# A change to a kernel

A Trainium2 kernel in Tile for eight cores. Each change is traced through the code before it is run; then its result is given, and at the end why.

## The inputs

From the reference program:

~~~python
D_MODEL = 1024
BATCH = 1
SEQ = 2048
DEPTH = 1
HEAD_DIM = 64
ATTN_WIDTH = D_MODEL // 2
CONV_WIDTH = D_MODEL // 4
POOL_WIDTH = D_MODEL // 4
MIX_WIDTH = ATTN_WIDTH + CONV_WIDTH + POOL_WIDTH
N_Q_HEADS = ATTN_WIDTH // HEAD_DIM
N_KV_HEADS = 2
KV_WIDTH = N_KV_HEADS * HEAD_DIM
CONV_K = 3
POOL_WINDOWS = (2, 4, 8, 16)
POOL_GROUP = POOL_WIDTH // len(POOL_WINDOWS)
IN_WIDTH = ATTN_WIDTH + 2 * KV_WIDTH + 3 * CONV_WIDTH + POOL_WIDTH
D_FF = 4 * D_MODEL
WINDOW = 128
BLOCK = 128
N_BUCKETS = 32
MAX_DISTANCE = 128
EPS = 1e-6
NEG = -1e30
kernel_name = "hymba_style_conv_swa_pool_hybrid"
_drawn_inputs = setup_float32
def setup_float32(seed: int = 0) -> dict:
    key = jax.random.key(0)
    ks = jax.random.split(key, 14)
    f32 = jnp.float32
    nrm = lambda k, shape, s: jax.random.normal(k, shape, f32) * s
    return {
        "x": nrm(ks[0], (BATCH, SEQ, D_MODEL), 1.0),
        "norm1": 1.0 + nrm(ks[1], (DEPTH, D_MODEL), 0.02),
        "w_in": nrm(ks[2], (DEPTH, D_MODEL, IN_WIDTH), D_MODEL ** -0.5),
        "conv_w": nrm(ks[3], (DEPTH, CONV_K, CONV_WIDTH), CONV_K ** -0.5),
        "sinks": nrm(ks[4], (DEPTH, N_Q_HEADS), 0.5),
        "pool_w": nrm(ks[5], (DEPTH, len(POOL_WINDOWS), POOL_GROUP, POOL_GROUP), POOL_GROUP ** -0.5),
        "pool_scale": 1.0 + nrm(ks[6], (DEPTH, POOL_WIDTH), 0.02),
        "w_out": nrm(ks[7], (DEPTH, MIX_WIDTH, D_MODEL), MIX_WIDTH ** -0.5),
        "norm2": 1.0 + nrm(ks[8], (DEPTH, D_MODEL), 0.02),
        "w1": nrm(ks[9], (DEPTH, D_MODEL, D_FF), D_MODEL ** -0.5),
        "w2": nrm(ks[10], (DEPTH, D_FF, D_MODEL), D_FF ** -0.5),
        "rel_bias": nrm(ks[11], (N_BUCKETS, N_Q_HEADS), 0.2),
        "final_norm": 1.0 + nrm(ks[12], (D_MODEL,), 0.02),
    }
def setup_float32(seed=0):
    import zlib
    import numpy as np
    out = dict(_drawn_inputs(seed))
    spreads = {}
    factors = {'norm1': 3.039,
     'sinks': 64.0,
     'pool_scale': 30.387,
     'norm2': 13.27,
     'rel_bias': 3.468,
     'final_norm': 8.313}
    for name, (base, spread) in spreads.items():
        noise = np.random.default_rng([zlib.crc32(name.encode()), seed]).standard_normal(out[name].shape)
        drawn = base * np.exp(spread * noise) if base else spread * noise
        out[name] = __import__('jax').numpy.asarray(drawn.astype(out[name].dtype))
    for name, factor in factors.items():
        out[name] = (out[name] * factor).astype(out[name].dtype)
    return out
def setup_inputs():
    return {k: jnp.asarray(v).astype(jnp.bfloat16) for k, v in setup_float32(0).items()}
~~~

## The kernel

This version passes the check below. Lines that stand in the diff are not repeated here, as marked.

~~~python
from contextlib import ExitStack
import ml_dtypes
import numpy as np
import concourse.bass as bass
import concourse.tile as tile
from concourse import mybir
BF = mybir.dt.bfloat16
F32 = mybir.dt.float32
ALU = mybir.AluOpType
ACT = mybir.ActivationFunctionType
AX = mybir.AxisListType
D = 1024
KT = 8
W_IN = 1792
DFF = 4096
FT = 32
EPS = 1e-6
NEG = -1e30
WINS = (2, 4, 8, 16)
def input_shard_spec():
    return {}
def _bucket(dist):
    n = np.maximum(dist, 0)
    nf = np.maximum(n, 1).astype(np.float32)
    large = 16 + (np.log(nf / np.float32(16)) / np.float32(np.log(8.0)) * np.float32(16)).astype(np.int32)
    large = np.minimum(large, 31)
    return np.where(n < 16, n, large)
def _consts():
    bf = ml_dtypes.bfloat16
    ident = np.eye(128, dtype=np.float32)
    flip = ident[::-1]
    pair = np.concatenate([np.concatenate([np.eye(64), np.eye(64)], 1)] * 2, 0).astype(np.float32)
    idj = np.concatenate([ident, flip], axis=1).astype(bf)
    i = np.arange(384)
    dist = 255 - i
    ok = (dist >= 0) & (dist < 128)
    onehot = np.zeros((33, 384), np.float32)
    b = _bucket(np.clip(dist, 0, 127))
    for c in range(384):
        if ok[c]:
            onehot[b[c], c] = 1.0
        else:
            onehot[32, c] = 1.0
    percore = np.zeros((8, 128, 40), np.float32)
    percore[1:, :, 0] = 1.0
    percore[0, :, 1] = NEG
    for blk in range(2):
        for half in range(2):
            w = WINS[blk * 2 + half]
            ps = slice(half * 64, half * 64 + 64)
            percore[:, ps, 2 + blk] = 1.0 / w
            for t in range(16):
                percore[:, ps, 4 + blk * 16 + t] = 1.0 / w
                percore[0, ps, 4 + blk * 16 + t] = 1.0 / min(t + 1, w)
    return idj, onehot.astype(bf), percore, pair
def kernel(tc: tile.TileContext, ins: dict, outs: list) -> None:
    nc = tc.nc
    idj_np, onehot_np, percore_np, pair_np = _consts()
    idj_d = nc.inline_tensor(idj_np, name="c_idj")
    oneh_d = nc.inline_tensor(onehot_np, name="c_onehot")
    pc_d = nc.inline_tensor(percore_np, name="c_percore")
    pair_d = nc.inline_tensor(pair_np, name="c_pair")
    x_d, out_d = ins["x"][0], outs[0][0]
    w_in = ins["w_in"][0]
    w_out = ins["w_out"][0]
    w1 = ins["w1"][0]
    w2 = ins["w2"][0]
    st = ExitStack()
    with st:
        wp = st.enter_context(tc.tile_pool(name="wst", bufs=9))
        pm = st.enter_context(tc.psum_pool(name="pmm", bufs=6))
        ptp = st.enter_context(tc.psum_pool(name="ptp", bufs=2))
        cpp = st.enter_context(tc.tile_pool(name="persist", bufs=1))
        est = ExitStack()
        cp = est.enter_context(tc.tile_pool(name="early", bufs=1))
        sp = est.enter_context(tc.tile_pool(name="work", bufs=2))
        dp = st.enter_context(tc.tile_pool(name="dscr", bufs=1, space=bass.MemoryType.DRAM))
        win = cp.tile([128, KT, W_IN], BF, name="win")
        w_in_r = w_in.rearrange("(k p) n -> p k n", p=128)
        def load_win(lo, hi):
            nc.sync.dma_start(out=win[:, :, lo:hi], in_=w_in_r[:, :, lo:hi])
        rb = cp.tile([33, 8], BF, name="rb")
        nc.vector.memset(rb[:], NEG)
        warm = cp.tile([128, 512], BF, name="warm")
        nc.vector.memset(warm[:], 0.0)
        epsc = cpp.tile([128, 1], F32, name="epsc")
        nc.vector.memset(epsc[:], EPS)
        ones32 = cp.tile([128, 128], F32, name="ones32")
# ... lines 89 to 104 stand in the diff
        flip = idj[:, 128:256]
        g1 = cp.tile([128, KT], BF, name="g1")
        nc.scalar.dma_start(out=g1[:], in_=ins["norm1"][0].rearrange("(k p) -> p k", p=128))
# ... lines 108 to 116 stand in the diff
        cw = cp.tile([128, 2, 3], BF, name="cw")
        for b in range(2):
            nc.sync.dma_start(
                out=cw[:, b, :], in_=ins["conv_w"][0].rearrange("k (b p) -> b p k", b=2)[b]
            )
        load_win(1024, 1280)
        load_win(1280, 1536)
        psl = cp.tile([128, 2], BF, name="psl")
        nc.sync.dma_start(out=psl[:], in_=ins["pool_scale"][0].rearrange("(b p) -> p b", b=2))
        for h in range(2):
            nc.sync.dma_start(
                out=pw[h * 64:h * 64 + 64, :, h * 64:h * 64 + 64],
# ... lines 129 to 159 stand in the diff
        for c in range(8):
# ... lines 161 to 202 stand in the diff
        nc.vector.tensor_tensor(out=rs3[:, 0:1], in0=rs3[:, 0:1], in1=pc[:, 0:1], op=ALU.mult)
        dex = cp.tile([128, 1], F32, name="dex")
        nc.scalar.activation(dex[:], epsc[:], ACT.Exp)
        dg = cp.tile([128, 3, 128], F32, name="dg")
        for b in range(3):
            nc.vector.tensor_scalar(out=dg[:, b, :], in0=ident, scalar1=rs3[:, b:b + 1], scalar2=None, op0=ALU.mult)
        def proj(cols, t0, t1):
            ps = pm.tile([128, t1 - t0], F32, name="mm")
            for k in range(KT):
                nc.tensor.matmul(ps[:], lhsT=win[:, k, cols], rhs=hT[:, k, t0:t1], start=k == 0, stop=k == KT - 1)
            return ps
        psk = proj(slice(512, 640), 0, 384)
        psv = pm.tile([128, 3, 128], F32, name="mm")
        for b in range(3):
            for k in range(KT):
                nc.tensor.matmul(psv[:, b, :], lhsT=hT[:, k, b * 128:b * 128 + 128], rhs=win[:, k, 640:768],
# ... lines 219 to 228 stand in the diff
        nc.vector.tensor_tensor(out=kTn[:], in0=psk[:], in1=rrow[:], op=ALU.mult)
        kTs = cp.tile([128, 384], BF, name="kTs")
        nc.scalar.activation(kTs[64:128, :], kTn[0:64, :], ACT.Copy)
        nc.vector.tensor_copy(out=kTs[0:64, :], in_=kTn[64:128, :])
        kTt = ((kTn, kTs), (kTs, kTn))
        v = cp.tile([128, 3, 128], BF, name="v")
        for b in range(3):
            nc.scalar.activation(v[:, b, :], psv[:, b, :], ACT.Copy, scale=rs3[:, b:b + 1])
        qT = cp.tile([128, 4, 256], BF, name="qT")
        for g2_ in range(2):
            psq = pm.tile([128, 2, 256], F32, name="mm")
            for gi in range(2):
                g = g2_ * 2 + gi
                for k in range(KT):
                    nc.tensor.matmul(psq[:, gi, :], lhsT=win[:, k, g * 128:g * 128 + 128], rhs=hT[:, k, 128:384],
                                     start=k == 0, stop=k == KT - 1)
            nc.vector.tensor_tensor(out=qT[:, g2_ * 2:g2_ * 2 + 2, :], in0=psq[:],
                                    in1=rrow8[:].unsqueeze(1).to_broadcast([128, 2, 256]), op=ALU.mult)
        mixT = cp.tile([128, KT, 256], BF, name="mixT")
        mx = [cp.tile([128, 8], F32, name=f"mx{b}") for b in range(2)]
        sm = [cp.tile([128, 8], F32, name=f"sm{b}") for b in range(2)]
        P = [cp.tile([128, 8, 256], BF, name=f"P{b}") for b in range(2)]
        tb0 = cp.tile([128, 8, 128], BF, name="tb0")
        nsink = cp.tile([128, 8], F32, name="nsink")
        sink32 = cp.tile([128, 8], F32, name="sink32")
        cw32 = cp.tile([128, 2, 3], F32, name="cw32")
        psl32 = cp.tile([128, 2], F32, name="psl32")
        banks, dgs, pTs, po = {}, {}, {}, {}
        def s_pe(b, kv):
            tv = tb[:].rearrange("p (k i r) j -> p k r i j", k=2, i=2)
            t0v = tb0[:].rearrange("p (k i r) j -> p k r i j", k=2, i=2)
            bk = [pm.tile([128, 2, 256], F32, name="mm") for _ in range(2)]
            for r in range(2):
                if b == 0:
                    nc.tensor.matmul(bk[r][:, :, 0:128], lhsT=flip, rhs=t0v[:, kv, r], start=True, stop=False,
                                     skip_group_check=True)
                    nc.tensor.matmul(bk[r][:, :, 128:256], lhsT=flip, rhs=tv[:, kv, r, :, 128:256], start=False,
                                     stop=False, skip_group_check=True)
                else:
                    nc.tensor.matmul(bk[r][:], lhsT=flip, rhs=tv[:, kv, r], start=True, stop=False,
                                     skip_group_check=True)
            for i in range(2):
                for r in range(2):
                    pr = slice(r * 64, r * 64 + 64)
                    nc.tensor.matmul(
                        bk[r][:, i, :], lhsT=qT[pr, kv * 2 + i, b * 128:b * 128 + 128],
                        rhs=kTt[kv][r][pr, b * 128:b * 128 + 256], start=False, stop=i == 1, skip_group_check=True,
                    )
            banks[b, kv] = bk
        def s_max(b, kv):
            hs = slice(kv * 4, kv * 4 + 4)
            for r in range(2):
                h0 = kv * 4 + r * 2
                nc.vector.tensor_reduce(out=mx[b][:, h0:h0 + 2], in_=banks[b, kv][r][:], axis=AX.X, op=ALU.max,
                                        negate=True)
                nc.vector.tensor_tensor(out=mx[b][:, h0:h0 + 2], in0=mx[b][:, h0:h0 + 2], in1=nsink[:, h0:h0 + 2],
                                        op=ALU.min)
        def s_exp(b, kv):
            for h in range(kv * 4, kv * 4 + 4):
                nc.scalar.activation(P[b][:, h, :], banks[b, kv][(h // 2) % 2][:, h % 2, :], ACT.Exp,
                                     bias=mx[b][:, h:h + 1], accum_out=sm[b][:, h:h + 1])
        es_t = {}
        def s_es(b, kv):
# ... lines 292 to 299 stand in the diff
            nc.vector.tensor_tensor(out=smv, in0=smv, in1=es_t[b, kv][:], op=ALU.add)
# ... lines 301 to 309 stand in the diff
            for j in range(2):
                pt = ptp.tile([128, 4, 128], F32, name="pt")
                for g in range(4):
                    nc.tensor.matmul(pt[:, g, :], lhsT=P[b][:, kv * 4 + g, j * 128:j * 128 + 128],
                                     rhs=dgs[b, kv][:, g], start=True, stop=True)
                if j == 0:
                    nc.vector.tensor_copy(out=pT[:, j], in_=pt[:])
# ... lines 317 to 340 stand in the diff
            u = ut[b]
            y = sp.tile([128, 256], F32, name="y")
            nc.vector.tensor_scalar(out=y[:], in0=u[:, 0:256], scalar1=cw32[:, b, 0:1], scalar2=None, op0=ALU.mult)
            for i in (1, 2):
                nc.vector.scalar_tensor_tensor(out=y[:], in0=u[:, i:i + 256], scalar=cw32[:, b, i:i + 1], in1=y[:],
                                               op0=ALU.mult, op1=ALU.add)
            nc.gpsimd.tensor_tensor(out=y[:], in0=y[:], in1=rrow[:, 128:384], op=ALU.mult)
            yt[b] = y
        def conv_b(b):
            psb = proj(slice(768 + b * 128, 896 + b * 128), 128, 384)
            nc.vector.tensor_tensor(out=mixT[:, 4 + b, :], in0=psb[:], in1=yt[b][:], op=ALU.mult)
        pt32, pwin, plt = {}, {}, {}
        def pool_p(b):
            c0 = b * 128
            pp = proj(slice(1536 + c0, 1664 + c0), 112, 384)
            p = sp.tile([128, 272], F32, name="p")
            nc.vector.tensor_tensor(out=p[:], in0=pp[:], in1=rrow[:, 112:384], op=ALU.mult)
            pt32[b] = p
        def pool_w(b):
# ... lines 360 to 419 stand in the diff
            for k in ks:
                for n in range(2):
# ... lines 422 to 593 stand in the diff
~~~

## The check

Each version is built for the chip and then run in the instruction-level simulator with its race detector on. The run must end, and the outputs must be finite and agree with the reference within bounds. A version can fail by a data race, a semaphore race, a deadlock, NaN or inf, wrong values, a read of memory that it has not written, or a refusal by the build. The simulator fills memory that was never written with NaN and refuses most reads of bytes that still belong to an earlier tile. Tile gives a tile its slot at its first write; tiles of one tag take their slots in the order in which the code first writes them, while other ready work may be reordered; a deadlock over slots is found when the kernel is built.

## Change 1, to the kernel above

~~~diff
--- before.py
+++ after.py
@@ -89,16 +89,15 @@
         nc.vector.memset(ones32[:], 1.0)
         pw = cp.tile([128, 2, 128], BF, name="pw")
         nc.vector.memset(pw[:], 0.0)
-        load_win(512, 768)
         pid = nc.sync.partition_id()
         xt = cp.tile([128, 3, D], BF, name="xt")
         for b in (1, 2):
             nc.sync.dma_start(out=xt[:, b, :], in_=x_d[bass.ds(pid * 256 + (b - 1) * 128, 128), :])
         nc.sync.dma_start(out=xt[:, 0, :], in_=x_d[bass.ds(((pid + 7) % 8) * 256 + 128, 128), :])
+        load_win(512, 768)
         pc = cp.tile([128, 40], F32, name="pc")
         nc.sync.dma_start(out=pc[:], in_=pc_d[bass.ds(pid, 1), :, :].rearrange("o p c -> (o p) c"))
         load_win(0, 256)
-        load_win(256, 512)
         idj = cp.tile([128, 256], BF, name="idj")
         nc.scalar.dma_start(out=idj[:], in_=idj_d[:, :])
         ident = idj[:, 0:128]
@@ -108,9 +107,24 @@
         nc.gpsimd.dma_start(out=rb[0:32, :], in_=ins["rel_bias"][:, :])
         oneh = cp.tile([33, 384], BF, name="oneh")
         nc.gpsimd.dma_start(out=oneh[:], in_=oneh_d[:, :])
+        mst = ExitStack()
+        ET = mybir.EngineType
+        mst.enter_context(tc.manual_schedule(engines={ET.PE, ET.Activation, ET.DVE, ET.Pool}))
         scr = dp.tile([8, 384], BF, name="scr")
         rsb = cp.tile([8, 384], BF, name="rsb")
         tb = cp.tile([128, 8, 256], BF, name="tb")
+        dsq = cpp.tile([128, 1], F32, name="dsq")
+        nc.scalar.activation(dsq[:], epsc[:], ACT.Sqrt)
+        wps = pm.tile([128, 512], F32, name="mm")
+        for i in range(8):
+            nc.tensor.matmul(wps[:], lhsT=warm[:, 0:128], rhs=warm[:], start=True, stop=True)
+        pb = pm.tile([8, 384], F32, name="mm")
+        nc.tensor.matmul(pb[:], lhsT=rb[:], rhs=oneh[:], start=True, stop=True)
+        nc.vector.tensor_copy(out=rsb[:], in_=pb[:])
+        nc.sync.dma_start(out=scr[:], in_=rsb[:])
+        load_win(256, 512)
+        s = scr[:]
+        nc.sync.dma_start(out=tb[:], in_=bass.AP(s.tensor, s.offset, [[1, 128], [384, 8], [1, 256]]))
         load_win(1536, 1792)
         sinks = cp.tile([128, 8], BF, name="sinks")
         nc.sync.dma_start(out=sinks[:], in_=ins["sinks"][0].partition_broadcast(128))
@@ -129,31 +143,29 @@
                 in_=ins["pool_w"][0].rearrange("(b h) c d -> h c b d", h=2)[h],
             )
         load_win(768, 1024)
-        g2 = cpp.tile([128, KT], BF, name="g2")
-        nc.sync.dma_start(out=g2[:], in_=ins["norm2"][0].rearrange("(k p) -> p k", p=128))
-        xr = cp.tile([128, 2, 512], BF, name="xr")
+        xr = cp.tile([128, 4, 512], BF, name="xr")
         for n in range(2):
             nc.sync.dma_start(
                 out=xr[n * 64:n * 64 + 64, :, :],
-                in_=x_d[bass.ds(pid * 256 + 128, 128), n * 512:n * 512 + 512].rearrange("(s t) c -> t s c", s=2),
+                in_=x_d[bass.ds(pid * 256, 256), n * 512:n * 512 + 512].rearrange("(s t) c -> t s c", s=4),
             )
         wo = cp.tile([128, KT, D], BF, name="wo")
         wo_r = w_out.rearrange("(g p) n -> p g n", p=128)
         for k in (4, 6, 0, 2):
             nc.sync.dma_start(out=wo[:, k:k + 2, :], in_=wo_r[:, k:k + 2, :])
+        g2 = cpp.tile([128, KT], BF, name="g2")
+        nc.sync.dma_start(out=g2[:], in_=ins["norm2"][0].rearrange("(k p) -> p k", p=128))
         pair = cpp.tile([128, 128], F32, name="pair")
         nc.sync.dma_start(out=pair[:], in_=pair_d[:, :])
         w1_r = w1.rearrange("(k p) n -> p k n", p=128)
         w2_r = w2.rearrange("(f p) n -> p f n", p=128)
         w1c, w2c = [], []
-        gfa = cpp.tile([128, D], BF, name="gfa")
         gfb = cpp.tile([128, 512], BF, name="gfb")
         for c in range(8):
             t = wp.tile([128, KT, 512], BF, name=f"w1c{c}", tag="w")
             nc.sync.dma_start(out=t[:], in_=w1_r[:, :, c * 512:(c + 1) * 512])
             w1c.append(t)
             if c == 1:
-                nc.sync.dma_start(out=gfa[:], in_=ins["final_norm"][:].partition_broadcast(128))
                 for n in range(2):
                     nc.sync.dma_start(out=gfb[n * 64:n * 64 + 64, :],
                                       in_=ins["final_norm"][n * 512:n * 512 + 512].partition_broadcast(64))
@@ -161,42 +173,30 @@
             t = wp.tile([128, 4, D], BF, name=f"w2c{c}", tag="w")
             nc.sync.dma_start(out=t[:], in_=w2_r[:, c * 4:(c + 1) * 4, :])
             w2c.append(t)
-        mst = ExitStack()
-        ET = mybir.EngineType
-        mst.enter_context(tc.manual_schedule(engines={ET.PE, ET.Activation, ET.DVE, ET.Pool}))
-        dsq = cpp.tile([128, 1], F32, name="dsq")
-        nc.scalar.activation(dsq[:], epsc[:], ACT.Sqrt)
-        wps = pm.tile([128, 512], F32, name="mm")
-        for i in range(8):
-            nc.tensor.matmul(wps[:], lhsT=warm[:, 0:128], rhs=warm[:], start=True, stop=True)
-        pb = pm.tile([8, 384], F32, name="mm")
-        nc.tensor.matmul(pb[:], lhsT=rb[:], rhs=oneh[:], start=True, stop=True)
-        nc.vector.tensor_copy(out=rsb[:], in_=pb[:])
-        nc.gpsimd.dma_start(out=scr[:], in_=rsb[:])
-        s = scr[:]
-        nc.gpsimd.dma_start(out=tb[:], in_=bass.AP(s.tensor, s.offset, [[1, 128], [384, 8], [1, 256]]))
         hT = cp.tile([128, KT, 384], BF, name="hT")
         def bcast_k(g, k0, kn, n):
             return g[:, k0:k0 + kn].unsqueeze(2).to_broadcast([128, kn, n])
         g1f = cp.tile([128, KT], F32, name="g1f")
         nc.vector.tensor_copy(out=g1f[:], in_=g1[:])
+        ms3 = cp.tile([128, 3], F32, name="ms3")
+        def sq_act(b):
+            junk = sp.tile([128, D], BF, name="junk", bufs=1)
+            nc.scalar.activation(junk[:], xt[:, b, :], ACT.Square, scale=1.0 / 32.0, accum_out=ms3[:, b:b + 1])
+        sq_act(1)
+        KD = 5
         for b in (1, 2, 0):
-            KD = 5 if b == 0 else 6
-            pt = ptp.tile([128, KT, 128], BF, name="pt")
+            ptd = ptp.tile([128, KD, 128], BF, name="pt")
+            pta = pm.tile([128, KT - KD, 128], BF, name="mm")
             for k in range(KT):
-                nc.tensor.transpose(pt[:, k, :], xt[:, b, k * 128:k * 128 + 128], ident)
+                nc.tensor.transpose(ptd[:, k, :] if k < KD else pta[:, k - KD, :], xt[:, b, k * 128:k * 128 + 128], ident)
             ts = slice(b * 128, b * 128 + 128)
-            nc.vector.tensor_tensor(out=hT[:, 0:KD, ts], in0=pt[:, 0:KD], in1=bcast_k(g1, 0, KD, 128), op=ALU.mult)
+            nc.vector.tensor_tensor(out=hT[:, 0:KD, ts], in0=ptd[:], in1=bcast_k(g1, 0, KD, 128), op=ALU.mult)
             for k in range(KD, KT):
-                nc.scalar.activation(hT[:, k, ts], pt[:, k, :], ACT.Copy, scale=g1f[:, k:k + 1])
-        ms3 = cp.tile([128, 3], F32, name="ms3")
-        for b in (1, 2, 0):
-            junk = sp.tile([128, D], BF, name="xb" if b == 0 else "junk", bufs=1)
-            if b == 0:
-                nc.vector.scalar_tensor_tensor(out=junk[:], in0=xt[:, b, :], scalar=1.0 / D, in1=xt[:, b, :],
-                                               op0=ALU.mult, op1=ALU.mult, accum_out=ms3[:, b:b + 1])
-            else:
-                nc.scalar.activation(junk[:], xt[:, b, :], ACT.Square, scale=1.0 / 32.0, accum_out=ms3[:, b:b + 1])
+                nc.scalar.activation(hT[:, k, ts], pta[:, k - KD, :], ACT.Copy, scale=g1f[:, k:k + 1])
+        sq_act(2)
+        xb = sp.tile([128, D], BF, name="xb", bufs=1)
+        nc.vector.scalar_tensor_tensor(out=xb[:], in0=xt[:, 0, :], scalar=1.0 / D, in1=xt[:, 0, :],
+                                       op0=ALU.mult, op1=ALU.mult, accum_out=ms3[:, 0:1])
         rs3 = cp.tile([128, 3], F32, name="rs3")
         nc.scalar.activation(rs3[:], ms3[:], ACT.Sqrt, bias=epsc[:])
         nc.vector.reciprocal(out=rs3[:], in_=rs3[:])
@@ -219,10 +219,10 @@
                                  start=k == 0, stop=k == KT - 1)
         prr = ptp.tile([128, 384], F32, name="pt")
         nc.tensor.matmul(prr[:], lhsT=ones32[:], rhs=dg[:].rearrange("p b t -> p (b t)"), start=True, stop=True)
-        rrow8 = cp.tile([128, 256], F32, name="rrow8")
-        nc.scalar.activation(rrow8[:], prr[:, 128:384], ACT.Copy, scale=0.125)
         rrow = cp.tile([128, 384], F32, name="rrow")
         nc.vector.tensor_copy(out=rrow[:], in_=prr[:])
+        rrow8 = cp.tile([128, 256], F32, name="rrow8")
+        nc.scalar.activation(rrow8[:], rrow[:, 128:384], ACT.Copy, scale=0.125)
         rrow2 = cp.tile([128, 258], F32, name="rrow2")
         nc.gpsimd.tensor_tensor(out=rrow2[:], in0=rrow[:, 126:384], in1=rrow[:, 126:384], op=ALU.mult)
         kTn = cp.tile([128, 384], BF, name="kTn")
@@ -292,8 +292,9 @@
             hs = slice(kv * 4, kv * 4 + 4)
             es = sp.tile([128, 4], F32, name="es")
             nc.vector.tensor_tensor(out=es[:], in0=sink32[:, hs], in1=mx[b][:, hs], op=ALU.add)
-            nc.scalar.activation(es[:], es[:], ACT.Exp)
             es_t[b, kv] = es
+        def s_es_exp(b, kv):
+            nc.scalar.activation(es_t[b, kv][:], es_t[b, kv][:], ACT.Exp)
         def s_norm(b, kv):
             hs = slice(kv * 4, kv * 4 + 4)
             smv = sm[b][:, hs]
@@ -301,9 +302,13 @@
             nc.vector.reciprocal(out=smv, in_=smv)
             d = sp.tile([128, 4, 128], BF, name="dgs")
             dgs[b, kv] = d
-            for g in range(4):
-                nc.vector.tensor_scalar(out=d[:, g], in0=ident, scalar1=sm[b][:, kv * 4 + g:kv * 4 + g + 1],
-                                        scalar2=None, op0=ALU.mult)
+            if b == 0:
+                nc.gpsimd.tensor_tensor(out=d[:], in0=ident.unsqueeze(1).to_broadcast([128, 4, 128]),
+                                        in1=smv.unsqueeze(2).to_broadcast([128, 4, 128]), op=ALU.mult)
+            else:
+                for g in range(4):
+                    nc.vector.tensor_scalar(out=d[:, g], in0=ident, scalar1=sm[b][:, kv * 4 + g:kv * 4 + g + 1],
+                                            scalar2=None, op0=ALU.mult)
         def pt_(b, kv):
             pT = sp.tile([128, 2, 4, 128], BF, name="pT", bufs=4)
             pTs[b, kv] = pT
@@ -317,24 +322,27 @@
                 else:
                     nc.scalar.activation(pT[:, j], pt[:], ACT.Copy)
         def pv(b):
-            po_ = pm.tile([128, 4, 128], F32, name="mm")
-            po[b] = po_
             for kv in range(2):
+                po_ = pm.tile([128, 2, 128], F32, name="mm")
                 for j in range(2):
                     for r in range(2):
-                        nc.tensor.matmul(po_[r * 64:r * 64 + 64, kv * 2:kv * 2 + 2],
+                        nc.tensor.matmul(po_[r * 64:r * 64 + 64, :],
                                          lhsT=v[:, b + j, kv * 64:kv * 64 + 64], rhs=pTs[b, kv][:, j, r * 2:r * 2 + 2],
                                          start=j == 0, stop=j == 1, skip_group_check=True)
-            nc.vector.tensor_copy(out=mixT[:, 0:2, b * 128:b * 128 + 128], in_=po_[:, 0:2])
-            nc.scalar.activation(mixT[:, 2:4, b * 128:b * 128 + 128], po_[:, 2:4], ACT.Copy)
+                dst = mixT[:, kv * 2:kv * 2 + 2, b * 128:b * 128 + 128]
+                if kv == 0:
+                    nc.vector.tensor_copy(out=dst, in_=po_[:])
+                else:
+                    nc.scalar.activation(dst, po_[:], ACT.Copy)
         ut, yt = {}, {}
         def conv_u(b):
             c0 = b * 128
             psc_ = proj(slice(1024 + c0, 1152 + c0), 126, 384)
             cs = sp.tile([128, 258], F32, name="cs", bufs=1)
-            nc.vector.tensor_tensor(out=cs[:], in0=psc_[:], in1=rrow2[:], op=ALU.mult)
+            nc.scalar.activation(cs[:], psc_[:], ACT.Copy)
+            nc.gpsimd.tensor_tensor(out=cs[:], in0=cs[:], in1=rrow2[:], op=ALU.mult)
             psh = proj(slice(1280 + c0, 1408 + c0), 126, 384)
-            u = sp.tile([128, 258], F32, name="u", bufs=1)
+            u = sp.tile([128, 258], F32, name="u")
             nc.vector.tensor_tensor(out=u[:], in0=psh[:], in1=cs[:], op=ALU.mult)
             ut[b] = u
         def conv_fir(b):
@@ -360,60 +368,29 @@
             cur, w = pt32[b], 1
             top = 4 if b == 0 else 16
             while w < top:
-                nxt = sp.tile([128, 272], F32, name=f"win{w}", bufs=2 if w < 4 else 1)
+                nxt = sp.tile([128, 272], F32, name=f"win{w}", bufs=1)
                 lo = slice(64, 128) if w * 2 == top else slice(0, 128)
+                if w * 2 == top:
+                    nc.scalar.activation(nxt[0:64, 16:272], cur[0:64, 16:272], ACT.Copy)
                 nc.gpsimd.tensor_tensor(out=nxt[lo, w * 2 - 1:272], in0=cur[lo, w * 2 - 1:272],
                                         in1=cur[lo, w - 1:272 - w], op=ALU.add)
-                if w * 2 == top:
-                    pwin[b] = (cur, nxt)
                 cur, w = nxt, w * 2
             p = pt32[b]
             pl = sp.tile([128, 256], BF, name="pl")
             plt[b] = pl
-            t16 = sp.tile([128, 16], F32, name="t16")
-            for h in range(2):
-                hs = slice(h * 64, h * 64 + 64)
-                nc.gpsimd.tensor_tensor(out=t16[hs, :], in0=pwin[b][h][hs, 16:32], in1=pc[hs, 4 + 16 * b:20 + 16 * b],
-                                        op=ALU.mult)
-            nc.gpsimd.tensor_tensor(out=pl[:, 0:16], in0=t16[:], in1=p[:, 16:32], op=ALU.subtract)
-        def pool_f(b):
-            for h in range(2):
-                hs = slice(h * 64, h * 64 + 64)
-                nc.vector.scalar_tensor_tensor(out=plt[b][hs, 16:], in0=pwin[b][h][hs, 32:272],
-                                               scalar=pc[hs, 2 + b:3 + b], in1=pt32[b][hs, 32:272],
-                                               op0=ALU.mult, op1=ALU.subtract)
+            nc.gpsimd.tensor_tensor(out=cur[:, 16:32], in0=cur[:, 16:32], in1=pc[:, 4 + 16 * b:20 + 16 * b], op=ALU.mult)
+            nc.gpsimd.tensor_tensor(out=cur[:, 32:272], in0=cur[:, 32:272],
+                                    in1=pc[:, 2 + b:3 + b].to_broadcast([128, 240]), op=ALU.mult)
+            nc.gpsimd.tensor_tensor(out=pl[:], in0=cur[:, 16:272], in1=p[:, 16:272], op=ALU.subtract)
         def pool_mix(b):
             pq = pm.tile([128, 256], F32, name="mm")
             nc.tensor.matmul(pq[:], lhsT=pw[:, b, :], rhs=plt[b][:], start=True, stop=True)
             nc.scalar.activation(mixT[:, 6 + b, :], pq[:], ACT.Copy, scale=psl32[:, b:b + 1])
-        x2a = cpp.tile([128, D], F32, name="x2a")
-        x2b = cpp.tile([128, 2, 512], F32, name="x2b")
+        x2 = cpp.tile([128, 4, 512], F32, name="x2")
         h2T = cpp.tile([128, KT, 256], BF, name="h2T")
-        pa = []
-        def out_a(ks, first, last):
-            if first:
-                pa.extend(pm.tile([128, 512], F32, name="mm") for _ in range(2))
-            for n in range(2):
-                for k in ks:
-                    nc.tensor.matmul(pa[n][:], lhsT=mixT[:, k, 0:128],
-                                     rhs=wo[:, k, n * 512:n * 512 + 512], start=first and k == ks[0],
-                                     stop=last and k == ks[-1], skip_group_check=True)
-        xb = sp.tile([128, D], BF, name="xb", bufs=1)
-        def fin_a():
-            for n in range(2):
-                ns = slice(n * 512, n * 512 + 512)
-                nc.vector.tensor_tensor(out=x2a[:, ns], in0=pa[n][:], in1=xt[:, 1, ns], op=ALU.add)
-                nc.scalar.activation(xb[:, ns], x2a[:, ns], ACT.Copy)
-        def tr_a():
-            for n in range(2):
-                pt = ptp.tile([128, 4, 128], BF, name="pt")
-                for c in range(4):
-                    nc.tensor.transpose(pt[:, c, :], xb[:, n * 512 + c * 128:n * 512 + c * 128 + 128], ident)
-                nc.vector.tensor_tensor(out=h2T[:, n * 4:n * 4 + 4, 0:128], in0=pt[:], in1=bcast_k(g2, n * 4, 4, 128),
-                                        op=ALU.mult)
         pbk, xbbs = {}, {}
-        def out_b(s_, ks, first, last):
-            t0 = 128 + s_ * 64
+        def out_p(s_, ks, first, last):
+            t0 = s_ * 64
             if first:
                 pbk[s_] = pm.tile([128, 512], F32, name="mm")
             ps = pbk[s_]
@@ -422,172 +399,183 @@
                     nc.tensor.matmul(ps[n * 64:n * 64 + 64, :], lhsT=mixT[:, k, t0:t0 + 64],
                                      rhs=wo[:, k, n * 512:n * 512 + 512], start=first and k == ks[0],
                                      stop=last and k == ks[-1], skip_group_check=True)
-        def fin_b(s_):
-            nc.vector.tensor_tensor(out=x2b[:, s_, :], in0=pbk[s_][:], in1=xr[:, s_, :], op=ALU.add)
+        def fin(s_, direct):
             xbb = sp.tile([128, 512], BF, name="xbb")
-            nc.scalar.activation(xbb[:], x2b[:, s_, :], ACT.Copy)
             xbbs[s_] = xbb
-        def tr_b(s_):
-            t0 = 128 + s_ * 64
+            if direct:
+                nc.vector.tensor_tensor(out=xbb[:], in0=pbk[s_][:], in1=xr[:, s_, :], op=ALU.add)
+            nc.vector.tensor_tensor(out=x2[:, s_, :], in0=pbk[s_][:], in1=xr[:, s_, :], op=ALU.add)
+            if not direct:
+                nc.scalar.activation(xbb[:], x2[:, s_, :], ACT.Copy)
+        def tr(s_):
+            t0 = s_ * 64
             pt = ptp.tile([128, 4, 128], BF, name="pt")
             for c in range(4):
                 nc.tensor.transpose(pt[:, c, :], xbbs[s_][:, c * 128:c * 128 + 128], ident)
             for n in range(2):
                 nc.vector.tensor_tensor(out=h2T[:, n * 4:n * 4 + 4, t0:t0 + 64], in0=pt[:, :, n * 64:n * 64 + 64],
                                         in1=bcast_k(g2, n * 4, 4, 64), op=ALU.mult)
-        pool_p(0)
-        pool_p(1)
-        pool_w(0)
-        conv_u(0)
+        NF = 3
+        fill = []
+        def ffn1(ps, f, t0, t1):
+            for k in range(KT):
+                nc.tensor.matmul(ps[:, t0:t1], lhsT=w1c[f // 4][:, k, (f % 4) * 128:(f % 4) * 128 + 128],
+                                 rhs=h2T[:, k, t0:t1], start=k == 0, stop=k == KT - 1, skip_group_check=True)
         nc.vector.tensor_scalar(out=cw32[:], in0=cw[:], scalar1=1.0, scalar2=None, op0=ALU.mult)
         sinks_p = sinks[:].rearrange("p (k i r) -> p k r i", k=2, i=2)
         nc.vector.tensor_scalar(out=nsink[:].rearrange("p (k r i) -> p k r i", k=2, r=2), in0=sinks_p, scalar1=-1.0,
                                 scalar2=None, op0=ALU.mult)
         nc.vector.tensor_scalar(out=sink32[:], in0=nsink[:], scalar1=-1.0, scalar2=None, op0=ALU.mult)
+        pool_p(0)
         nc.vector.tensor_scalar(out=tb0[:], in0=tb[:, :, 0:128], scalar1=pc[:, 1:2], scalar2=None, op0=ALU.add)
+        pool_p(1)
         s_pe(0, 0)
         s_max(0, 0)
+        s_es(0, 0)
         s_exp(0, 0)
-        conv_fir(0)
-        s_es(0, 0)
-        pool_w(1)
-        conv_u(1)
+        s_es_exp(0, 0)
+        conv_u(0)
+        pool_w(0)
         s_pe(0, 1)
         s_max(0, 1)
+        s_es(0, 1)
         s_exp(0, 1)
+        s_es_exp(0, 1)
+        conv_u(1)
         s_norm(0, 0)
+        conv_fir(0)
+        s_pe(1, 0)
+        s_max(1, 0)
+        s_es(1, 0)
+        s_exp(1, 0)
+        s_es_exp(1, 0)
+        pool_w(1)
+        conv_b(0)
+        s_norm(0, 1)
+        pt_(0, 0)
         conv_fir(1)
-        s_es(0, 1)
-        s_pe(1, 0)
-        conv_b(0)
-        s_max(1, 0)
-        s_exp(1, 0)
-        s_norm(0, 1)
-        s_es(1, 0)
-        conv_b(1)
-        pt_(0, 0)
         s_pe(1, 1)
         s_max(1, 1)
+        s_es(1, 1)
         s_exp(1, 1)
+        s_es_exp(1, 1)
+        conv_b(1)
+        s_norm(1, 0)
         pt_(0, 1)
-        s_norm(1, 0)
-        s_es(1, 1)
         pv(0)
         nc.vector.tensor_scalar(out=psl32[:], in0=psl[:], scalar1=1.0, scalar2=None, op0=ALU.mult)
-        pool_f(0)
-        pool_f(1)
         pool_mix(0)
         pool_mix(1)
+        HI, LO = (4, 5, 6, 7), (0, 1, 2, 3)
+        out_p(0, HI, True, False)
         pt_(1, 0)
-        out_a((4, 5, 6, 7), True, False)
+        out_p(0, LO, False, True)
         s_norm(1, 1)
+        out_p(1, HI, True, False)
         pt_(1, 1)
-        out_a((0, 1, 2, 3), False, True)
+        fin(0, False)
+        out_p(1, LO, False, True)
         pv(1)
-        fin_a()
-        out_b(0, (4, 5, 6, 7, 0, 1, 2, 3), True, True)
-        fin_b(0)
-        tr_a()
-        out_b(1, (4, 5, 6, 7, 0, 1, 2, 3), True, True)
-        fin_b(1)
-        tr_b(0)
-        NF = 3
-        fill = [pm.tile([128, 256], F32, name="mm") for _ in range(NF)]
-        def ffn1(ps, f, t0, t1):
-            for k in range(KT):
-                nc.tensor.matmul(ps[:, t0:t1], lhsT=w1c[f // 4][:, k, (f % 4) * 128:(f % 4) * 128 + 128],
-                                 rhs=h2T[:, k, t0:t1], start=k == 0, stop=k == KT - 1, skip_group_check=True)
+        fin(1, False)
+        out_p(2, HI, True, False)
+        tr(0)
+        out_p(3, HI, True, False)
+        tr(1)
+        out_p(2, LO, False, True)
+        fin(2, True)
+        out_p(3, LO, False, True)
+        fin(3, True)
         for f in range(NF):
-            ffn1(fill[f], f, 0, 192)
-        tr_b(1)
+            fill.append(pm.tile([128, 256], F32, name="mm"))
+            ffn1(fill[f], f, 0, 128)
+        tr(2)
+        for f in range(NF):
+            ffn1(fill[f], f, 128, 192)
+        tr(3)
+        for f in range(NF):
+            ffn1(fill[f], f, 192, 256)
         mst.close()
         est.close()
         cp = st.enter_context(tc.tile_pool(name="late", bufs=1, reuse_waits="tile"))
         sp = st.enter_context(tc.tile_pool(name="work2", bufs=2, reuse_waits="tile"))
         h1T = cp.tile([128, FT, 256], BF, name="h1T")
-        recv = [cp.tile([128, 8, D if t == 0 else 512], BF, name=f"recv{t}") for t in range(3)]
-        mine = [cp.tile([128, D if t == 0 else 512], BF, name=f"mine{t}") for t in range(3)]
+        NR = 5
+        recv = [cp.tile([128, 8, 512 if t < 3 else 256], BF, name=f"recv{t}") for t in range(NR)]
+        mine = [cp.tile([128, 512 if t < 3 else 256], BF, name=f"mine{t}") for t in range(NR)]
         cc = st.enter_context(
-            tc.collective(replica_groups=[list(range(8))], shared_outs=[r[:] for r in recv], sems=3)
+            tc.collective(replica_groups=[list(range(8))], shared_outs=[r[:] for r in recv], sems=NR)
         )
+        mst2 = ExitStack()
+        mst2.enter_context(tc.manual_schedule(engines={ET.PE, ET.Activation, ET.DVE}))
+        msq = cp.tile([128, 4], F32, name="msq")
+        r2 = cp.tile([128, 4], F32, name="r2")
+        junk = sp.tile([128, 512], BF, name="junk")
         for f in range(FT):
             if f < NF:
                 ps = fill[f]
-                ffn1(ps, f, 192, 256)
             else:
                 ps = pm.tile([128, 256], F32, name="mm")
                 ffn1(ps, f, 0, 256)
             r = sp.tile([128, 256], F32, name="r", bufs=3)
             nc.scalar.activation(r[:], ps[:], ACT.Relu)
             nc.vector.tensor_tensor(out=h1T[:, f, :], in0=r[:], in1=r[:], op=ALU.mult)
-        r2a = cp.tile([128, 1], F32, name="r2a")
-        msq = cp.tile([128, 3], F32, name="msq")
-        junk = sp.tile([128, D], BF, name="junk")
-        nc.scalar.activation(junk[:], x2a[:], ACT.Square, scale=1.0 / 32.0, accum_out=msq[:, 0:1])
-        for s_ in range(2):
-            nc.scalar.activation(junk[:, 0:512], x2b[:, s_, :], ACT.Square, scale=1.0 / 32.0,
-                                 accum_out=msq[:, 1 + s_:2 + s_])
-        nc.vector.tensor_scalar(out=r2a[:], in0=msq[:, 0:1], scalar1=EPS, scalar2=None, op0=ALU.add)
-        nc.vector.reciprocal(out=r2a[:], in_=r2a[:])
-        pp2 = ptp.tile([128, 2], F32, name="pt")
-        nc.tensor.matmul(pp2[:], lhsT=pair[:], rhs=msq[:, 1:3], start=True, stop=True)
-        r2b = cp.tile([128, 2], F32, name="r2b")
-        nc.vector.tensor_scalar(out=r2b[:], in0=pp2[:], scalar1=EPS, scalar2=None, op0=ALU.add)
-        nc.vector.reciprocal(out=r2b[:], in_=r2b[:])
+            if 6 <= f < 10:
+                nc.scalar.activation(junk[:], x2[:, f - 6, :], ACT.Square, scale=1.0 / 32.0,
+                                     accum_out=msq[:, f - 6:f - 5])
+            if f == 13:
+                pp2 = ptp.tile([128, 4], F32, name="pt")
+                nc.tensor.matmul(pp2[:], lhsT=pair[:], rhs=msq[:], start=True, stop=True)
+                nc.vector.tensor_scalar(out=r2[:], in0=pp2[:], scalar1=EPS, scalar2=None, op0=ALU.add)
+                nc.vector.reciprocal(out=r2[:], in_=r2[:])
         nc.scalar.activation(dsq[:], epsc[:], ACT.Sqrt)
-        pss = [pm.tile([128, 512], F32, name="mm") for _ in range(2)]
-        for f in range(FT):
-            for n in range(2):
-                nc.tensor.matmul(pss[n][:], lhsT=h1T[:, f, 0:128], rhs=w2c[f // 4][:, f % 4, n * 512:n * 512 + 512],
-                                 start=f == 0, stop=f == FT - 1)
-        ms2 = cp.tile([128, 4], F32, name="ms2")
-        y = sp.tile([128, D], F32, name="y", bufs=1)
-        for n in range(2):
-            ns = slice(n * 512, n * 512 + 512)
-            nc.vector.scalar_tensor_tensor(out=y[:, ns], in0=pss[n][:], scalar=r2a[:], in1=x2a[:, ns],
-                                           op0=ALU.mult, op1=ALU.add)
-            nc.scalar.activation(junk[:, ns], y[:, ns], ACT.Square, scale=1.0 / 32.0, accum_out=ms2[:, n:n + 1])
-        ms = cp.tile([128, 1], F32, name="msa")
-        nc.vector.tensor_tensor(out=ms[:], in0=ms2[:, 0:1], in1=ms2[:, 1:2], op=ALU.add)
-        rs = cp.tile([128, 1], F32, name="rsa")
-        nc.scalar.activation(rs[:], ms[:], ACT.Sqrt, bias=epsc[:])
-        nc.vector.reciprocal(out=rs[:], in_=rs[:])
-        nc.vector.scalar_tensor_tensor(out=mine[0][:], in0=y[:], scalar=rs[:], in1=gfa[:], op0=ALU.mult, op1=ALU.mult)
-        cc.remote_dma_broadcast_einops(recv[0][:], mine[0][:], remote_sem=cc.sems[0], repeat="R p f -> S p R f")
-        for s_ in range(2):
+        ysb = {}
+        def ffn2(s_):
             ps = pm.tile([128, 512], F32, name="mm")
-            t0 = 128 + s_ * 64
+            t0 = s_ * 64
             for f in range(FT):
                 for n in range(2):
                     nc.tensor.matmul(ps[n * 64:n * 64 + 64, :], lhsT=h1T[:, f, t0:t0 + 64],
                                      rhs=w2c[f // 4][:, f % 4, n * 512:n * 512 + 512],
                                      start=f == 0, stop=f == FT - 1, skip_group_check=True)
+                if f == 3 and s_ > 0:
+                    finish(s_ - 1)
             y = sp.tile([128, 512], F32, name="yb")
             mq = sp.tile([128, 2], F32, name="mq")
             for n in range(2):
                 ns = slice(n * 256, n * 256 + 256)
-                nc.vector.scalar_tensor_tensor(out=y[:, ns], in0=ps[:, ns], scalar=r2b[:, s_:s_ + 1], in1=x2b[:, s_, ns],
+                nc.vector.scalar_tensor_tensor(out=y[:, ns], in0=ps[:, ns], scalar=r2[:, s_:s_ + 1], in1=x2[:, s_, ns],
                                                op0=ALU.mult, op1=ALU.add)
                 nc.scalar.activation(junk[:, ns], y[:, ns], ACT.Square, scale=1.0 / 32.0, accum_out=mq[:, n:n + 1])
             yg = sp.tile([128, 512], F32, name="yg")
             nc.vector.tensor_tensor(out=yg[:], in0=y[:], in1=gfb[:], op=ALU.mult)
+            ysb[s_] = (mq, yg)
+        def finish(s_):
+            mq, yg = ysb[s_]
             pq = ptp.tile([128, 1], F32, name="pt")
             for n in range(2):
                 nc.tensor.matmul(pq[:], lhsT=pair[:], rhs=mq[:, n:n + 1], start=n == 0, stop=n == 1)
             rs = sp.tile([128, 1], F32, name="rsb")
             nc.scalar.activation(rs[:], pq[:], ACT.Sqrt, bias=epsc[:])
             nc.vector.reciprocal(out=rs[:], in_=rs[:])
-            nc.vector.tensor_scalar(out=mine[1 + s_][:, 0:256], in0=yg[:, 0:256], scalar1=rs[:], scalar2=None,
-                                    op0=ALU.mult)
-            nc.scalar.activation(mine[1 + s_][:, 256:512], yg[:, 256:512], ACT.Copy, scale=rs[:])
-            cc.remote_dma_broadcast_einops(recv[1 + s_][:], mine[1 + s_][:], remote_sem=cc.sems[1 + s_],
-                                           repeat="R p f -> S p R f")
-        for t in range(3):
+            if s_ < 3:
+                lo, hi = mine[s_][:, 0:256], mine[s_][:, 256:512]
+            else:
+                lo, hi = mine[3][:], mine[4][:]
+            nc.vector.tensor_scalar(out=lo, in0=yg[:, 0:256], scalar1=rs[:], scalar2=None, op0=ALU.mult)
+            nc.scalar.activation(hi, yg[:, 256:512], ACT.Copy, scale=rs[:])
+            for t in ((s_,) if s_ < 3 else (3, 4)):
+                cc.remote_dma_broadcast_einops(recv[t][:], mine[t][:], remote_sem=cc.sems[t], repeat="R p f -> S p R f")
+        for s_ in range(4):
+            ffn2(s_)
+        finish(3)
+        mst2.close()
+        for t in range(NR):
             cc.wait_inc(cc.sems[t], 16, acquire=[recv[t][:]])
-        out_a = out_d.rearrange("(r t p) d -> t p r d", r=8, t=2)
-        nc.sync.dma_start(out=out_a[0], in_=recv[0][:])
-        out_b = out_d.rearrange("(r x t) (n c) -> x n t r c", r=8, x=4, n=2)
-        for s_ in range(2):
+        out_b = out_d.rearrange("(r s t) (n c) -> s n t r c", r=8, s=4, n=2)
+        for t in range(NR):
             for n in range(2):
                 eng = nc.sync if n == 0 else nc.scalar
-                eng.dma_start(out=out_b[2 + s_, n], in_=recv[1 + s_][n * 64:n * 64 + 64])
+                o = out_b[min(t, 3), n]
+                if t >= 3:
+                    o = o[:, :, (t - 3) * 256:(t - 3) * 256 + 256]
+                eng.dma_start(out=o, in_=recv[t][n * 64:n * 64 + 64])
~~~

### Trace

1. Hunks in order.
 - Input loads: `load_win(512, 768)` moves behind the `xt` loads, `load_win(256, 512)` behind the `scr` store.
 - `mst` opens earlier. The warm-up, `pb`, `rsb`, `scr` and `tb` steps move up, and the `scr` and `tb` DMAs go from gpsimd to sync.
 - `xr` becomes `[128, 4, 512]`, `g2` loads later, `gfa` goes.
 - Transposes split into `ptd` (tag pt, 5 chunks) and `pta` (tag mm, 3 chunks). The squares move, and `xb` becomes its own tile.
 - `rrow8` is read from `rrow`.
 - `s_es` splits, `s_norm` uses gpsimd for b=0, `pv` gets a bank per kv.
 - `conv_u` goes via ACT and Pool; `u` gets two slots.
 - `pool_w` finishes on Pool, `pool_f` goes, `win{w}` has one slot.
 - The output projection becomes four 64-token slices (`out_p`, `fin`, `tr`, `x2`), and the call order is new.
 - The tail has five `recv`/`mine`/sems, `mst2`, `ffn2`/`finish` and a new output mapping.

2. Sync queue. Can `nc.sync.dma_start(out=scr[:], in_=rsb[:])` stall for ever? It waits for the DVE copy of `pb`, which waits for the `rb`/`oneh` matmul. Those operands arrive through a DVE memset and gpsimd DMAs, and `warm` through a memset. Nothing in that chain needs a later sync DMA, so there is no cycle. The `tb` load reads `scr` through a hand-built access pattern on `s.tensor`. The Trainium skill says two DMAs on one queue are not ordered in completion, so a semaphore is needed. The pattern keeps the tile's own tensor and offset, which is the handle on which dependencies are recorded. This is the ordering most dependent on the builder.

3. Weight slots: tag "w" has 9 slots and 16 tiles. `w1c[0..7]` and `w2c[0]` fill nine, and `w2c[1]` waits for `w1c[0]`, last read at f=3. `w2c[7]` waits for `w1c[6]`, last read at f=27. No ffn1 matmul reads w2c, so the chain advances. These DMAs now stand inside `mst`, but its engine set does not name the sync engine. The body of `manual_schedule` is not printed.

4. First stage. `ptd[:, k, :] if k < KD else pta[:, k - KD, :]`: k=0 goes to ptd 0, k=4 to ptd 4, k=5 to pta 0, k=7 to pta 2. Each tile is bf16 from bf16, 1280 and 768 bytes, inside one bank. DVE reads all of `ptd`, and ACT reads `pta` 0..2 into hT 5..7. ms3 columns 1 and 2 come from `sq_act`, column 0 from the DVE op, all before `rs3`. `rrow` is written before `rrow8` reads it.

5. The mm tag has six slots; is any tile first written before a release that comes later in code? `wps`, `pb` and the ptas are released by the loop's end. `psk` and `psv` go at kTn and v. Each `s_pe` pair is released by its `s_exp`, before the next `s_pe`. `pbk[0]` and `pbk[1]` are open beside two `po_` tiles at `pv(1)`: at most four. `pbk[2]` and `pbk[3]` follow `fin(0)` and `fin(1)`. The three fills follow `fin(3)`, and from f=3 they are freed in order. The count never passes six, and the manual engines run in code order.

6. Small tags of two slots.
 - es: (0,0), (0,1), then `s_norm(0, 0)` before `s_es(1, 0)`, and `s_norm(0, 1)` before `s_es(1, 1)`.
 - dgs: `pt_(0, 0)` precedes `s_norm(1, 0)`, and `pt_(0, 1)` precedes `s_norm(1, 1)`.
 - xbb: `tr(0)` and `tr(1)` precede `fin(2)` and `fin(3)`.
 - y: `conv_b(0)` precedes `conv_fir(1)`, and only two y tiles exist.
 - pT: four slots, four tiles.

7. Gpsimd operands. `s_norm` multiplies `ident` by `smv`, both in SBUF; `cs` is evacuated by ACT before gpsimd touches it. No Pool operand is in PSUM. The broadcast shapes agree at [128, 4, 128] and [128, 240].

8. Pool windows. b=0, w=1: nxt[0:128, 1:272] is written. w=2: ACT copies the lower half 16:272 (window 2), and Pool writes the upper half 3:272 from cur[3:272] and cur[1:270], both written. b=1, w=8: upper half 15:272 from cur[15:272] and cur[7:264], with win4 written from 7; the lower half holds window 8. That matches WINS. Columns 16:32 are scaled by pc[4+16b...], 32:272 by 1/w, then p is subtracted. The single slots per `win{w}` are safe because the last reader in `pool_w(0)` comes before `pool_w(1)` on Pool. The ACT copy waits only for earlier Pool work.

9. `pv`: `po_[r * 64:r * 64 + 64, :]` with start at j=0. r=0 writes quadrants 0-1 and r=1 quadrants 2-3. The Trainium skill's PSUM page makes first_mm clear only the written quadrants of the bank, so r=1's start does not clear r=0. kv lands in mixT chunks 2kv and 2kv+1.

10. `out_p`: start at HI k=4 per n, LO without start, stop at k=3, n halves on separate quadrants. The other matmuls between HI and LO use other banks. mixT chunks 4..7 are written by `conv_b` and `pool_mix` before the first HI; LO columns 0:128 follow `pv(0)`, and slices 2 and 3 follow `pv(1)`. xr slice s holds tokens 64s..64s+63 with column half n, as `ps` does. `tr`: pt[:, c, n*64:...] goes to chunk n*4+c, correct.

11. Fill: three starts in one bank, at columns 0:128, 128:192 and 192:256. Each start clears bits of the bank, but each earlier group is already complete, so its data stays. h2T columns are ready after tr(0)-tr(1), tr(2), tr(3) respectively.

12. Second norm: msq columns 0..3 are written at f=6..9, `pp2` at f=13. `pair` adds the two column halves of each token; scale 1/32 squared is 1/1024. r2 = 1/(ms+eps) fits the squared relu. `r2[:, s_:s_ + 1]` matches x2's slice layout.

13. Tail. ffn2(1) at f=3 calls `finish(0)`, whose mq and yg exist; ffn2(3) calls finish(2), then finish(3) is called outside. mq and yg hold two live at most. Its `pq` is in ptp, away from `ps`. At s_=3, lo and hi are `mine[3]` and `mine[4]`, 256 wide. Output: t=0 uses out_b[0, n], t=4 uses out_b[3, n] columns 256:512, shapes [64, 8, 256]. Each of the five semaphores takes one broadcast per core and waits 16, the same proportion as before. The bodies of the collective calls are not shown.

14. Space: recv stays 3·8192 + 2·4096 = 32768 bytes, x2 is 8192 like x2a plus x2b. `gfa`, fp32 `y` of [128, D] and spare win slots go; xr gains 2048. There is no net growth of note.

15. Names: `finish` is defined before ffn2 is called, `sp` in `sq_act` and `fin` is still the early pool, and no use of `x2a`, `gfa`, `pool_f` or `pwin` stays in the printed lines.

16. Weighing: no fault was found. The riskiest new access is the sync-issued `tb` load from `scr` with another DMA between; it is closed by `bass.AP(s.tensor, s.offset, ...)`, which keeps the tracked tensor. The forecast is that it passes, with residual doubt on builder handling of `manual_schedule` and five collective semaphores.

Verdict before the run: it passes the check (chance of passing: 82 in 100).

### Result

The version passed the check.

## Why change 1 passed

A near version deadlocked:

~~~text
concourse.bass_interp.DeadlockException: Deadlock detected!
Tile u_509 (needed by I-510, InstTensorTensor from kernel.py::346) is waiting for a slot of tag 'u' (without tag= or offset=, a tile's tag is its name) of pool 'work' (bufs=1); all of that tag's slots are held by u_456.
Tile w2c1_210 (needed by I-211, InstDMACopy from kernel.py::174) is waiting for a slot of tag 'w' of pool 'wst' (bufs=9); all of that tag's slots are held by w1c0_190, w1c1_192, w1c2_196, w1c3_198, w1c4_200, w1c5_202, w1c6_204, w1c7_206, w2c0_208.
If the tiles on a line above must be live at the same time, raise bufs= for their tag or give some of them another tag.
[cut]
~~~

From that version to this one:

~~~diff
--- before.py
+++ after.py
@@ -343,5 +343,5 @@
             nc.gpsimd.tensor_tensor(out=cs[:], in0=cs[:], in1=rrow2[:], op=ALU.mult)
             psh = proj(slice(1280 + c0, 1408 + c0), 126, 384)
-            u = sp.tile([128, 258], F32, name="u", bufs=1)
+            u = sp.tile([128, 258], F32, name="u")
             nc.vector.tensor_tensor(out=u[:], in0=psh[:], in1=cs[:], op=ALU.mult)
             ut[b] = u
~~~

The place that the near version broke is the slot of tag `u`. The change reorders the calls: `conv_u(0)`, then `conv_u(1)`, then `s_norm(0, 0)` and `conv_fir(0)`. The DVE is among the engines of `tc.manual_schedule`, so its instructions stay in code order. When `conv_u(1)` writes its `u`, the tile of `conv_u(0)` is still owed its three reads in `conv_fir(0)`, which stand behind that write on the same engine. Two tiles must be live, and `u = sp.tile([128, 258], F32, name="u")` takes the pool's `bufs=2`.

The near version has `bufs=1` there, the only difference. Its message names the pair: `u_509` waits for tag 'u' (bufs=1), held by `u_456`. The holder is released only after `conv_fir(0)`, which cannot pass the waiting write. The line on `w2c1_210` is likely a consequence: `w1c0_190` is released by `ffn1` matmuls that never get their turn.

The rule comes from the code's manual order and from the message: where the earlier tiles' reads stand behind the new tile's first write on the same manually ordered engine, a tag needs as many slots as tiles live together in that order. In the kernel before the change `bufs=1` was enough, because `conv_fir(0)` came before `conv_u(1)`.

On a chip. No chip run of this version is shown, and a pass in the simulator leaves that open.

The trace in hindsight. The forecast was right, but the deciding check is missing: step 1 notes that `u` gets two slots, and step 6, on two-slot tags, never counts `u` against the new call order. Step 5 has "`pbk[0]` and `pbk[1]` are open beside two `po_` tiles at `pv(1)`: at most four": in code order `fin(0)` precedes `pv(1)`, so `pbk[0]` is no longer open there. Step 5 also has "from f=3 they are freed in order": the three fills are read by the Relu at f=0, 1 and 2. Step 16 names the `tb` load as the riskiest access; the slot of `u` is the one a near run breaks. The pass settles, in the simulator, the doubts on `manual_schedule`, the `scr` to `tb` order and the five semaphores.

To carry over. When calls are reordered under a manual schedule, list for each small tag each tile's first write on an engine that the schedule names and, on that engine, the last read of each earlier tile of the tag; if, with n slots, n earlier tiles still have that read behind the write, the order deadlocks: for example, give the tag more slots or some of its tiles another tag, or put a read before the write again.
